# A change to a kernel

A Trainium2 kernel in raw Bass. Each change is traced through the code before it is run; then its result is given, and at the end why.

## The inputs

From the reference program:

~~~python
D_MODEL = 1024
BATCH = 1
SEQ = 1024
DEPTH = 2
GRID_W = 64
CTX_LEN = 256
HEAD_DIM = 64
ROPE_THETA = 10000.0
NORM_EPS = 1e-6
Q_BLOCK = 128
MIX_WIDTH = D_MODEL
A_HEADS = (MIX_WIDTH // 2) // (2 * HEAD_DIM)
A_QK = A_HEADS * 2 * HEAD_DIM
A_VDIM = 2 * HEAD_DIM
A_WIDTH = A_HEADS * A_VDIM
B_HEADS = (MIX_WIDTH // 2) // HEAD_DIM
B_WIDTH = B_HEADS * HEAD_DIM
NA_ROWS = 8
NA_COLS = 16
EVEN_IN = 2 * A_QK + A_WIDTH + 3 * B_WIDTH
C_HEADS = (MIX_WIDTH // 2) // HEAD_DIM
C_KV_HEADS = 2
C_REP = C_HEADS // C_KV_HEADS
C_Q = C_HEADS * HEAD_DIM
C_KV = C_KV_HEADS * HEAD_DIM
WINDOW = 128
D_HEADDIM = 64
D_INNER = MIX_WIDTH // 2
D_HEADS = D_INNER // D_HEADDIM
D_GROUPS = 2
D_HPG = D_HEADS // D_GROUPS
D_STATE = 128
D_CONV = 5
D_XBC = D_INNER + 2 * D_GROUPS * D_STATE
SSD_CHUNK = 128
ODD_IN = C_Q + 2 * C_KV + D_XBC + D_INNER + 2 * D_HEADS
N_EXPERTS = 16
EXPERT_FF = D_MODEL
CAPACITY_FACTOR = 2
~~~

The reference program's inputs, by name, type and shape:

~~~text
x: float32 [1, 1024, 1024]
c: float32 [1, 1024]
ctx: float32 [1, 256, 1024]
c_ctx: float32 [1024]
l0_w_mod: float32 [1024, 6144]
l0_b_mod: float32 [6144]
l0_g_pre_mix: float32 [1024]
l0_g_post_mix: float32 [1024]
l0_g_pre_ffn: float32 [1024]
l0_g_post_ffn: float32 [1024]
l0_w_in: float32 [1024, 3072]
l0_w_out: float32 [1024, 1024]
l0_lam_q1: float32 [64]
l0_lam_k1: float32 [64]
l0_lam_q2: float32 [64]
l0_lam_k2: float32 [64]
l0_subln_g: float32 [128]
l0_rpb: float32 [8, 15, 31]
l0_w_router: float32 [1024, 16]
l0_w_gate: float32 [16, 1024, 1024]
l0_w_up: float32 [16, 1024, 1024]
l0_w_down: float32 [16, 1024, 1024]
l1_w_mod: float32 [1024, 6144]
l1_b_mod: float32 [6144]
l1_g_pre_mix: float32 [1024]
l1_g_post_mix: float32 [1024]
l1_g_pre_ffn: float32 [1024]
l1_g_post_ffn: float32 [1024]
l1_w_in: float32 [1024, 2320]
l1_w_out: float32 [1024, 1024]
l1_sinks: float32 [8]
l1_conv_w: float32 [5, 1, 1024]
l1_conv_b: float32 [1024]
l1_a_log_f: float32 [8]
l1_a_log_b: float32 [8]
l1_dt_bias_f: float32 [8]
l1_dt_bias_b: float32 [8]
l1_d_skip: float32 [8]
l1_gnorm_g: float32 [512]
l1_w_router: float32 [1024, 16]
l1_w_gate: float32 [16, 1024, 1024]
l1_w_up: float32 [16, 1024, 1024]
l1_w_down: float32 [16, 1024, 1024]
~~~

## The kernel

This version passes the check below. Parts that the changes do not touch are left out, as marked.

~~~python
from contextlib import ExitStack
import math
import concourse.bass as bass
from concourse import mybir
F32 = mybir.dt.float32
I32 = mybir.dt.int32
U32 = mybir.dt.uint32
ALU = mybir.AluOpType
ACT = mybir.ActivationFunctionType
AX = mybir.AxisListType
P = 128
BANK = 512
D = 1024
KD = D // P
SEQ, CTX = 1024, 256
NTX, NTC = SEQ // P, CTX // P
NT = NTX + NTC
ROWS = SEQ + CTX
EPS = 1e-6
NEG = -1e30
E = 16
CAPX, CAPC = 2 * SEQ // E, 2 * CTX // E
HD = 64
START = 1
# ... lines 25 to 27 left out
    def __init__(self, nc, stack):
        self.nc, self.stack, self.ready, self.spent, self.count = nc, stack, [], [], 0
# ... lines 30 to 49 left out
    def __init__(self, nc, name):
        self.nc, self.name, self.stack, self.sems = nc, name, ExitStack(), []
    def __enter__(self):
        return self
    def sb(self, name, shape, dt=F32):
        return self.stack.enter_context(self.nc.sbuf_tensor(f"{self.name}_{name}", shape, dt))
    def ps(self, name, shape, dt=F32):
        return self.stack.enter_context(self.nc.psum_tensor(f"{self.name}_{name}_ps", shape, dt))
    def sem(self, name):
        s = Stage.signals.take()
        self.sems.append(s)
        return s
# ... lines 62 to 70 left out
    def __init__(self, nc, K, name, side=None):
        self.nc, self.K, self.name, self.side, self.stack = nc, K, name, side, ExitStack()
    def __enter__(self):
        return self
    def sb(self, name, shape, dt=F32):
        return self.stack.enter_context(self.nc.sbuf_tensor(f"{self.name}_{name}", shape, dt, side=self.side))
    def sem(self, name):
        return Stage.signals.take()
# ... lines 79 to 82 left out
    def __init__(self, eng, sem):
        self.eng, self.sem, self.before, self.base, self.n = eng, sem, 0, 0, 0
# ... lines 85 to 89 left out
        self.before, self.n, self.per = self.before + self.n, 0, per
# ... lines 91 to 95 left out
def after(eng, sem, value):
    if not isinstance(value, int) or value > 0:
        eng.wait_ge(sem, START + value)
# ... lines 99 to 102 left out
GROUPS = 4
# ... lines 104 to 109 left out
class ProjectAhead(Ahead):
    SLOTS = 4
    HALF = NT // 2
# ... lines 113 to 115 left out
        self.sources, self.g_pre = sources, g_pre
# ... lines 117 to 126 left out
    def load(self, sp):
        for i in range(2):
            sp.dma_start(self.xt[:, i], self.rows(self.ORDER[i])).then_inc(self.xt_in[i], 16)
        sp.dma_start(self.w[:, 0], self.w_rows[:, :, 0:BANK]).then_inc(self.w_sem[0], 16)
        for i in range(2, self.SLOTS):
            sp.dma_start(self.xt[:, i], self.rows(self.ORDER[i])).then_inc(self.xt_in[i], 16)
def modulation(nc, K, c, c_ctx, third, following):
    w_mod, b_mod, mod = third
# ... lines 135 to 141 left out
        turned = st.ps("turned", [P, GROUPS, P])
        cond_in, bias_in, exp_done, silu_done, acc_done, rows_done, turned_done, cleared, vec_done, step = (
            st.sem(n) for n in ("cond_in", "bias_in", "exp_done", "silu_done", "acc_done", "rows_done", "turned_done", "cleared", "vec_done", "step"))
# ... lines 145 to 198 left out
class RestOfModulation:
    SLOTS = 4
    def __init__(self, nc, st, K, rest, acc, name="mod", places=None, w_in=None):
        self.nc, self.rest, self.acc, self.gate = nc, rest, acc, K.gate
        self.steps = KD * len(rest)
# ... lines 204 to 209 left out
        self.bias_in, self.multiplied, self.added, self.stored = (st.sem(f"{name}_{n}") for n in ("bias_in", "multiplied", "added", "stored"))
        self.w_in = [st.sem(f"{name}_w_in{s}") for s in range(self.slots)] if w_in is None else w_in
    def load(self, eng, n):
        a, k = divmod(n, KD)
        if n >= self.slots:
            eng.wait_ge(self.multiplied, START + n - self.slots + 1)
        eng.dma_start(self.places[n % self.slots], self.rest[a][0][k * P:(k + 1) * P, :]).then_inc(self.w_in[n % self.slots], 16)
# ... lines 217 to 241 left out
    def __init__(self, nc, K, third):
        super().__init__(nc, K, "down_ahead")
        self.third = third
        self.wd = self.sb("wd", [P, 2, KD, BANK])
        flat = self.wd[:].rearrange("p h k n -> p (h k n)")
        self.places = [flat[:, s * THIRD:(s + 1) * THIRD] for s in range(RestOfModulation.SLOTS)]
        self.w_in = [self.sem(f"mod_w_in{s}") for s in range(len(self.places))]
    def load(self, eng):
        for n, place in enumerate(self.places):
            eng.dma_start(place, self.third[0][n * P:(n + 1) * P, :]).then_inc(self.w_in[n], 16)
# ... lines 252 to 257 left out
        sb, sem = self.sb, self.sem
# ... lines 259 to 263 left out
        self.rope_in, self.const_in, self.rope_done, self.t_done, self.t_out, self.dve_step, self.pool_step = (sem(n) for n in (
            "rope_in", "const_in", "rope_done", "t_done", "t_out", "dve_step", "pool_step"))
# ... lines 266 to 287 left out
        which, tiles = self.PREP[at]
# ... lines 289 to 296 left out
        which, tiles = self.PREP[at]
# ... lines 298 to 301 left out
def project(nc, K, begun, following, res, mod, w_in, proj, window_bias):
    ROUNDS = w_in.shape[1] // BANK
    SLOTS, ORDER, PAIRS = ProjectAhead.SLOTS, ProjectAhead.ORDER, ProjectAhead.HALF
    HALF, COLS = KD // 2, BANK // 2
# ... lines 306 to 309 left out
    with Stage(nc, "proj0") as st:
# ... lines 311 to 314 left out
        hT = st.sb("hT", [P, KD, ROWS])
# ... lines 316 to 320 left out
        X = [st.ps(f"x{s}", [P, BANK]) for s in range(2)]
        Z, W = st.ps("z", [P, BANK]), st.ps("w", [P, BANK])
        T = tp[0]
# ... lines 324 to 329 left out
        pool_step = st.sem("pool_step")
        stored = [st.sem(f"stored{s}") for s in range(2)]
# ... lines 332 to 335 left out
        def tokens(p, half):
            t = half * PAIRS + p
            return slice(t * P, (t + 1) * P)
# ... lines 339 to 389 left out
                def keep(b):
                    act.wait_ge(mm_done, START + b * STEPS + 1)
                    after(act, dve_out, 3 * b)
                    nc.scalar.activation(kept[:, 0], X[b % 2][:, left], ACT.Copy).then_inc(act_out, 1)
                    act.wait_ge(mm_done, START + b * STEPS + 2)
                    nc.scalar.activation(kept[:, 1], Z[:, left], ACT.Copy).then_inc(act_out, 1)
                    act.wait_ge(mm_done, START + b * STEPS + 3)
                    nc.scalar.activation(kept[:, 2], X[b % 2][:, left], ACT.Copy).then_inc(act_out, 1)
# ... lines 398 to 556 left out
        self.ident = stack.enter_context(nc.sbuf_tensor("ident", [P, P], F32))
# ... lines 558 to 561 left out
            filled = st.sem("filled")
# ... lines 563 to 581 left out
def differential_attention(nc, K, first, following, proj, layer_idx, out, rest):
# ... lines 583 to 587 left out
    SLOTS = 3
# ... lines 589 to 594 left out
        first, n = (0, NT) if t < NTX else (NTX, NTC)
# ... lines 596 to 604 left out
    with Stage(nc, "attn_a") as st:
# ... lines 606 to 624 left out
        S = [[st.ps(f"s{s}{m}", [P, BANK]) for m in range(2)] for s in range(2)]
        T = [st.ps(f"t{s}", [P, 4, P]) for s in range(2)]
        O = st.ps("o", [P, BANK])
        const_in, rope_done, t_done, t_out, q_in, k_in = first.const_in, first.rope_done, first.t_done, first.t_out, first.q_in, first.k_in
        (s_done, r_done, c_done, a_done, o_done, o_out, lam_sum, lam_exp, dve_step, pool_step) = (st.sem(n) for n in (
            "s_done r_done c_done a_done o_done o_out lam_sum lam_exp dve_step pool_step").split())
# ... lines 631 to 633 left out
        stored = [st.pool_sem(K, f"stored{s}") for s in range(2)]
# ... lines 635 to 702 left out
                def exp(n, m):
                    s, w = n % SLOTS, keys(n % NT)[1]
                    act.wait_ge(copied[m], START + chunk_at[n + 1])
                    if n >= SLOTS:
                        act.wait_ge(c_done, START + n - SLOTS + 1)
                    nc.scalar.activation(e[:, s, m, 0:w], e[:, s, m, 0:w], ACT.Exp, bias=nmx[:, s, m:m + 1], scale=-1.0,
                                         accum_out=sums[:, s, m:m + 1]).then_inc(exp_done[m], 1)
# ... lines 710 to 881 left out
    def __init__(self, nc, st, rpb, skewed, lines):
        self.nc, self.rpb, self.skewed, self.lines = nc, rpb, skewed, lines
        self.win = st.sb("win", [GRID, 2, 15 * GRID])
        self.mask = st.sb("mask", [GRID, GRID])
        self.zeroed, self.cleared, self.spread_done, self.masked, self.step = (
            st.sem(n) for n in ("zeroed", "cleared", "spread_done", "masked", "bias_step"))
        self.win_in, self.win_out = ([st.sem(f"{n}{s}") for s in range(2)] for n in ("win_in", "win_out"))
# ... lines 889 to 902 left out
        def load(h):
            if h >= 2:
                sp.wait_ge(self.win_out[h % 2], START + 16 * (h // 2))
            sp.dma_start(self.win[:, h % 2].rearrange("w (b c) -> w b c", c=GRID), skew[:, h * 15:(h + 1) * 15, 15:15 + GRID]).then_inc(self.win_in[h % 2], 16)
# ... lines 907 to 916 left out
        link = Link(pool, self.step)
        link(nc.gpsimd.memset(mask[:], 0.0))
        link(nc.gpsimd.affine_select(out=mask[:, 0:48], in_=mask[:, 0:48], compare_op=ALU.is_ge, fill=NEG,
                                     base=8, pattern=[[1, 48]], channel_multiplier=-1))
        link(nc.gpsimd.affine_select(out=mask[:, 16:64], in_=mask[:, 16:64], compare_op=ALU.is_ge, fill=NEG,
                                     base=7 - 16, pattern=[[-1, 48]], channel_multiplier=1))
# ... lines 923 to 928 left out
    def __init__(self, nc, K, proj):
        super().__init__(nc, K, "near_ahead")
        self.q, self.k = self.sb("q", [P, NT, P]), self.sb("k", [P, NT, P])
        self.qT, self.kT = self.sb("qT", [P, ROWS]), self.sb("kT", [P, ROWS])
        self.q_in, self.k_in = self.sem("q_in"), self.sem("k_in")
        self.rows = proj.rearrange("(t p) n -> p t n", p=P)
# ... lines 935 to 938 left out
    def __init__(self, nc, K, proj):
        super().__init__(nc, K, "band_ahead", side="right")
        self.q, self.k = self.sb("q", [P, NT, P]), self.sb("k", [P, NT, P])
        self.q_in, self.k_in = self.sem("q_in"), self.sem("k_in")
        self.rows = proj.rearrange("(t p) n -> p t n", p=P)
# ... lines 944 to 948 left out
    def __init__(self, nc, K, n, w_out, w_router, queries):
        super().__init__(nc, K, f"mix{n}_ahead", side="right")
        self.w_out, self.w_router = w_out, w_router
        self.turned = self.sb("turned", [P, KD // 2, queries])
        self.from_turned = range(4, 8) if n == 0 else range(0, 4)
        self.from_rows = range(0, 4) if n == 0 else range(4, 8)
        self.now = [k for k in range(KD) if n == 1 or k != 3]
        self.w = {k: self.sb(f"w{k}", [P, D]) for k in self.now}
        self.w_in = self.sem("w_in")
# ... lines 958 to 964 left out
    def load_weights(self, sp):
        for k in self.now:
            self.load_chunk(sp, k, self.w[k], self.w_in)
def local_attention(nc, K, kind, proj, lines=None, sinks=None, first=None, following=None):
# ... lines 969 to 975 left out
    SLOTS = 4
# ... lines 977 to 990 left out
        first, end = span(t)
# ... lines 992 to 1019 left out
    with Stage(nc, "attn_" + kind) as st:
# ... lines 1021 to 1036 left out
        S = [[st.ps(f"s{s}{m}", [P, BANK]) for m in range(2)] for s in range(2)]
        T = [st.ps(f"tr{s}", [P, 4, P]) for s in range(3)]
        O = st.ps("o", [P, 2, 2, P])
        (ready, s_done, r_done, rw_done, t_done, o_done, o_out, pool_step, dve_step, const_in) = (st.sem(n) for n in (
            "ready s_done r_done rw_done t_done o_done o_out pool_step dve_step const_in").split())
# ... lines 1042 to 1075 left out
        with nc.Block() as block:
# ... lines 1077 to 1161 left out
            def turned(eng, n, j):
# ... lines 1163 to 1166 left out
            def _(act):
                def exp(n, m):
# ... lines 1169 to 1278 left out
            def _(pe):
# ... lines 1280 to 1336 left out
                for n in range(ITEMS):
# ... lines 1338 to 1346 left out
                    turn_factor(n)
                    for which, tiles in prep_of(n):
# ... lines 1349 to 1355 stand in the diff
    PAIRS = tiles // 2
    SEQUENCE = [t for p in range(NTX // 2) for t in (p, p + NTX // 2)] + list(range(NTX, tiles))
    ORDER = list(first.from_turned) + list(first.from_rows)
    left, right = slice(0, BANK), slice(BANK, D)
    with Stage(nc, name) as st:
        turned, w, w_in = first.turned, dict(first.w), first.w_in
# ... lines 1362 to 1364 left out
        wr = st.sb("wr", [P, KD, E])
# ... lines 1366 to 1374 left out
        hT = st.sb("hT", [P, KD, P])
# ... lines 1376 to 1381 left out
        ms = st.sb("ms", [P, 2, 2])
        rs = st.sb("rs", [P, 2, 2])
# ... lines 1384 to 1402 stand in the diff
            return slice(SEQUENCE[n] * P, (SEQUENCE[n] + 1) * P)
        with nc.Block() as block:
            @block.sync
            def _(sp):
                def load(n):
                    slot, at = n % 2, tokens(n)
                    if n >= 2:
                        sp.wait_ge(to_done, START + n - 1)
                    sp.dma_start(ot[:, slot, :], mixed[at, ROWS0:ROWS0 + HALF * P]).then_inc(o_in[slot], 16)
# ... lines 1412 to 1425 left out
                sp.dma_start(gpost[:], row(g_post, D)).then_inc(vec_in, 16)
                sp.dma_start(g[:], columns(g_pre)).then_inc(vec_in, 16)
                load_residual(0)
                sp.dma_start(wr[:], first.w_router.rearrange("(k p) n -> p k n", p=P)).then_inc(wr_in, 16)
                load_residual(1)
                load(2)
                load(3)
                for n in range(2, tiles):
# ... lines 1434 to 1442 stand in the diff
                def rsqrt(n, which, done):
# ... lines 1444 to 1449 stand in the diff
                    pool.wait_ge(ms2, START + n + 1)
                    rsqrt(n, 1, rs2)
            @block.scalar
            def _(act):
                def keep(p, i, bank, step):
                    act.wait_ge(mm_done, START + STEPS * p + step + 1)
                    after(act, dve_out, 3 * p)
                    nc.scalar.activation(part[:, i], bank[:], ACT.Copy).then_inc(act_out, 1)
# ... lines 1458 to 1473 left out
                def scaled(n):
                    slot, at = n % 2, tokens(n)
                    act.wait_ge(rs2, START + n + 1)
                    if n >= 2:
                        act.wait_ge(n_out[slot], START + 16 * (n // 2))
                    nc.scalar.activation(xn[:, slot, :], xr[:, slot, :], ACT.Copy, scale=rs[:, slot, 1:2]).then_inc(xn_done, 1)
                    act.wait_ge(xn_done, START + n + 1)
                    act.dma_start(res[at, :], xr[:, slot, :]).then_inc(x_out[slot], 16)
                    act.dma_start(normed[at, :], xn[:, slot, :]).then_inc(n_out[slot], 16)
# ... lines 1483 to 1489 stand in the diff
                                                 scale=gain[:, cond, k:k + 1])
                    a.then_inc(ha, 1)
# ... lines 1492 to 1500 stand in the diff
                        square_y(c)
                        square_x(c)
                    keep(p, 0, X[p % 2], 0)
                    if p:
                        turned_normed(a)
# ... lines 1506 to 1522 stand in the diff
                    scaled(a + 2)
                a, c = tiles - 2, tiles - 1
# ... lines 1525 to 1537 stand in the diff
                link = Link(dve, dve_step)
                top, low = [w[k] for k in ORDER[:HALF]], [w[k] for k in ORDER[HALF:]]
                def turned_rows(n):
# ... lines 1541 to 1544 left out
                    dve.sem_inc(o_out, 1)
# ... lines 1546 to 1582 left out
                def summed(n):
# ... lines 1584 to 1586 left out
                    dve.wait_ge(x_in[slot], START + 16 * (n // 2 + 1))
                    nc.vector.scalar_tensor_tensor(xr[:, slot, :], tmp[:], rs[:, slot, 0:1], xr[:, slot, :], ALU.mult, ALU.add).then_inc(x_done, 1)
                def turned_normed(n):
                    cond = cond_of(n)
                    dve.wait_ge(tx_done, START + n + 1)
                    for k in range(4):
                        v = nc.vector.tensor_scalar(hT[:, k, :], TX[0][:, k, :], gain[:, cond, k:k + 1], shift[:, cond, k:k + 1],
                                                    ALU.mult, ALU.add)
                    v.then_inc(hv, 1)
                def affinities(n):
                    dve.wait_ge(l_done, START + n + 1)
                    nc.vector.tensor_reduce(nmx[:], L[:, 0:E], AX.X, ALU.max, negate=True).then_inc(mx_done, 1)
                    dve.wait_ge(ex_done, START + n + 1)
# ... lines 1600 to 1609 stand in the diff
                turned_rows(1)
                row_sums(0)
# ... lines 1612 to 1615 left out
                column_sums(3)
                dve.wait_ge(vec_in, START + 16 * (3 * conds + 2))
# ... lines 1618 to 1645 stand in the diff
                a, c = tiles - 2, tiles - 1
# ... lines 1647 to 1654 stand in the diff
            @block.tensor
            def _(pe):
                def turn_rows(n):
                    pe.wait_ge(o_in[n % 2], START + 16 * (n // 2 + 1))
# ... lines 1659 to 1708 left out
                    mm.then_inc(mm_done, 1)
                def turn_normed(n):
                    pe.wait_ge(xn_done, START + n + 1)
                    if n >= 1:
                        pe.wait_ge(hv, START + n)
                        pe.wait_ge(ha, START + n)
                    for k in range(KD):
                        mm = nc.tensor.transpose(TX[k // 4][:, k % 4, :], xn[:, n % 2, k * P:(k + 1) * P], K.ident[:])
                    mm.then_inc(tx_done, 1)
# ... lines 1718 to 1733 stand in the diff
                    step(p, 0)
                    if p:
                        turn_normed(a)
                    else:
                        turn_rows(1)
                    step(p, 1)
                    step(p, 2)
                    if p:
                        logits(a)
# ... lines 1743 to 1774 stand in the diff
        self.rval = st.sb("rval", [self.lanes, CAPX])
        self.ridf = st.sb("ridf", [self.lanes, CAPX])
        self.t = st.sb("t", [P, 6, E])
        self.first = st.sb("first", [P, E])
        self.weight = st.sb("weight", [P, E + 1])
        self.index = st.sb("index", [P, E + 1], I32)
        if with_ctx:
            self.strip = st.sb("strip", [P, 1])
            self.four = st.sb("four", [P, E])
            self.weight_c = st.sb("weight_c", [P, E + 1])
# ... lines 1785 to 1808 stand in the diff
            if j + 8 < CAPX:
                link(nc.vector.match_replace(work[:], val[:, j:j + 8], work[:], -1.0))
# ... lines 1811 to 1819 left out
        t, bank = self.t, self.bank
        first, second = self.lane(0), self.lane(1)
# ... lines 1822 to 1844 left out
class FrontAhead(Ahead):
    SLOTS = 3
    def __init__(self, nc, K, res, mod, last_mod, g_post, g_pre, w_in, conv_w, conv_b, a_logs, dt_biases):
        super().__init__(nc, K, "front_ahead", side="right")
        self.res, self.mod, self.last_mod, self.g_post, self.g_pre, self.conv_w, self.conv_b = res, mod, last_mod, g_post, g_pre, conv_w, conv_b
# ... lines 1850 to 1858 left out
        self.gate_in, self.vec_in, self.wk_in, self.cw_in, self.rate_in = (self.sem(n) for n in ("gate_in", "vec_in", "wk_in", "cw_in", "rate_in"))
        self.xt_in = [self.sem(f"xt_in{s}") for s in range(self.SLOTS)]
        self.w_sem = [self.sem(f"w_in{s}") for s in range(2)]
    def load(self, sp):
# ... lines 1863 to 1881 left out
class FinishAhead(Ahead):
    def __init__(self, nc, K, res, mod, g_post):
        super().__init__(nc, K, "finish_ahead", side="right")
        self.res, self.mod, self.g_post = res, mod, g_post
        self.x = self.sb("x", [P, NTX, D])
        self.gate, self.gpost = self.sb("gate", [P, D]), self.sb("gpost", [P, D])
        self.vec_in, self.x_in = self.sem("vec_in"), self.sem("x_in")
    def load(self, sp):
        sp.dma_start(self.gate[:], row(self.mod[0, 5 * D:6 * D], D)).then_inc(self.vec_in, 16)
# ... lines 1891 to 1903 stand in the diff
        wd = down.wd if down else st.sb("wd", [P, 2, KD, BANK])
# ... lines 1905 to 1916 left out
        TP = [st.ps(f"tp{h}", [P, 4, P]) for h in range(2)]
        Y = [st.ps(f"y{h}", [P, BANK]) for h in range(2)]
        conds = 2 if with_ctx else 1
        mods = 0
        if down:
            mods = 1
            gates_up = [w[:, h].rearrange("p k n -> p (k n)")[:, s * THIRD:(s + 1) * THIRD] for h in range(2) for w in (wg, wu) for s in range(2)]
            opening = RestOfModulation(nc, st, K, [down.third], Y[1], "opening", down.places, down.w_in)
# ... lines 1925 to 1933 left out
        if ends:
# ... lines 1935 to 1938 left out
            (gate_done, ms_done, rs_done, m_done, x_done, stored, row_done, row_ms, row_rs, row_gated, row_out, row_step) = (st.sem(n) for n in (
# ... lines 1940 to 1951 stand in the diff
        LC, YCS = P, 1
        def half_of(weights, e, h):
            return weights[bass.ds(e, 1), :, h * BANK:(h + 1) * BANK].rearrange("a (k p) n -> p (a k) n", p=P)
# ... lines 1955 to 1971 stand in the diff
                sp.dma_start(g[:], columns(g_pre)).then_inc(vec_in, 16)
# ... lines 1973 to 1989 stand in the diff
                        for n in range(h * HALF, (h + 1) * HALF):
                            closing.load(sp, n)
# ... lines 1992 to 2008 left out
            def _(pool):
                link = Link(pool, pool_step)
                def gather(e):
# ... lines 2012 to 2016 left out
                    pool.sem_inc(begun, 1)
                    pool.indirect_dma_start(xg[:], None, normed, bass.IndirectOffsetOnAxis(ap=ixg[:, 0:1], axis=0)).then_inc(g_done, 16)
                    if with_ctx:
                        pool.indirect_dma_start(xc[:], None, normed, bass.IndirectOffsetOnAxis(ap=ixgc[:, 0:1], axis=0)).then_inc(g_done, 16)
                def chosen(e):
                    link(nc.gpsimd.tensor_copy(ixs[:], choice.index[:, bass.ds(e, 1)]))
                    link(nc.gpsimd.tensor_copy(wt[:], choice.weight[:, bass.ds(e, 1)]))
                    if with_ctx:
# ... lines 2025 to 2036 stand in the diff
                        pool.sem_inc(begun, 1)
                        pool.indirect_dma_start(moe.rearrange("t (j c) -> (t j) c", j=4), bass.IndirectOffsetOnAxis(ap=ixsc[:, 0:1], axis=0), yc[:], None,
                                                compute_op=ALU.add).then_inc(s_done, 16)
                    pool.wait_ge(yv, START + e + mods + 1)
                    pool.wait_ge(ya, START + e + 1)
                    pool.sem_inc(begun, 1)
# ... lines 2043 to 2269 left out
class Kept:
    def __init__(self, nc, stack):
        def sb(name, shape):
            return stack.enter_context(nc.sbuf_tensor(f"kept_{name}", shape, F32))
        self.hT = sb("hT", [P, KD, ROWS])
# ... lines 2275 to 2279 left out
def front(nc, K, kept, first, res, proj, moe):
    SLOTS = FrontAhead.SLOTS
# ... lines 2282 to 2285 left out
    hT = kept.hT
    EARLY_M, EARLY_X = 7, 5
    with Stage(nc, "front") as st:
        xt, g, shift, gain, gpost, gate, wk, w, cw = (
            first.xt, first.g, first.shift, first.gain, first.gpost, first.gate, first.wk, first.w, first.cw)
        gate_in, vec_in, wk_in, cw_in, xt_in, w_sem = first.gate_in, first.vec_in, first.wk_in, first.cw_in, first.xt_in, first.w_sem
# ... lines 2292 to 2308 left out
        T = [tp[0][0], tp[0][1], tp[1][0]]
# ... lines 2310 to 2314 left out
        m_in, x_out = ([st.sem(f"{n}{t}") for t in range(NT)] for n in ("m_in", "x_out"))
        x_in = {t: st.sem(f"x_in{t}") for t in range(SLOTS, NT)}
# ... lines 2317 to 2322 left out
        stored = [st.sem(f"stored{s}") for s in range(4)]
# ... lines 2324 to 2326 left out
                def load(t):
                    sp.dma_start(m_of(t), moe[t * P:(t + 1) * P, :]).then_inc(m_in[t], 16)
                    if t >= SLOTS + EARLY_X:
                        sp.wait_ge(xn_done, START + t - SLOTS - EARLY_X + 1)
                        sp.wait_ge(x_out[t - SLOTS - EARLY_X], START + 16)
                    if t >= SLOTS:
                        sp.dma_start(x_of(t), res[t * P:(t + 1) * P, :]).then_inc(x_in[t], 16)
# ... lines 2334 to 2567 left out
def scan(nc, K, kept, w_in, proj, d_skip, gnorm_g, rope, out, following):
# ... lines 2569 to 2581 left out
    seen, ends = {}, {}
# ... lines 2583 to 2589 left out
    with Stage(nc, "scan") as st:
# ... lines 2591 to 2601 left out
        ex = st.sb("ex", [P, 2, H8, P])
# ... lines 2603 to 2618 left out
        ST, OF, YD, F = (st.ps(n, [P, BANK]) for n in ("st", "of", "yd", "f"))
# ... lines 2620 to 2646 left out
        with nc.Block() as block:
# ... lines 2648 to 2707 left out
            def _(act):
# ... lines 2709 to 2727 left out
                def filled(f):
# ... lines 2729 to 2763 left out
            def _(dve):
# ... lines 2765 to 2806 left out
                def normed(j):
# ... lines 2808 to 2891 left out
def trunk(nc, t, out):
    def dram(name, shape, dt=F32):
        return nc.dram_tensor(name, shape, dt, kind="Internal").ap()
    res = dram("res", (ROWS, D))
# ... lines 2896 to 2902 stand in the diff
    rope = (t["rope_cos"], t["rope_sin"])
    with ExitStack() as stack, nc.allow_non_contiguous_dma(reason="vectors are spread over the partitions, and weights read in column blocks"):
        Stage.signals = Signals(nc, stack)
        K = Constants(nc, stack)
        first, *rest = thirds([(t[f"l{n}_w_mod"], t[f"l{n}_b_mod"], mods[n]) for n in range(2)])
        for n in range(2):
            layer = {name[3:]: ap for name, ap in t.items() if name.startswith(f"l{n}_")}
            with_ctx = n == 0
            tiles = NT if with_ctx else NTX
            if n == 0:
# ... lines 2913 to 2920 left out
                mix_ahead = MixAhead(nc, K, n, layer["w_out"], layer["w_router"], ROWS)
                with near_ahead:
                    local_attention(nc, K, "near", projs[n], lines=lines, first=near_ahead, following=mix_ahead)
            else:
                with ExitStack() as shared:
                    kept = Kept(nc, shared)
                    with following:
                        front(nc, K, kept, following, res, projs[n], moe)
                    band_ahead = BandAhead(nc, K, projs[n])
                    scan(nc, K, kept, layer["w_in"], projs[n], layer["d_skip"], layer["gnorm_g"], rope, mixed, band_ahead)
                mix_ahead = MixAhead(nc, K, n, layer["w_out"], layer["w_router"], SEQ)
# ... lines 2932 to 2948 stand in the diff
_INS = (["x", "c", "ctx", "c_ctx"] + [f"l{n}_{name}" for n in range(2) for name in _COMMON]
# ... lines 2950 to 2970 left out
~~~

## The check

Each version is built for the chip and then run in the instruction-level simulator with its race detector on. The run must end, and the outputs must be finite and agree with the reference within bounds. A version can fail by a data race, a semaphore race, a deadlock, NaN or inf, wrong values, a read of memory that it has not written, or a refusal by the build. The simulator fills memory that was never written with NaN and refuses most reads of bytes that still belong to an earlier tile.

## Change 1, to the kernel above

~~~diff
--- before.py
+++ after.py
@@ -1349,7 +1349,7 @@
                         prepare(n // NQ + 1, which, tiles, turn_at[n + 1] - 1)
                     for j in range(turns):
                         weigh_values(n, j)
-def mix_out(nc, name, K, first, tiles, mixed, mod, g_post, g_pre, res, normed, affinity, down=None):
+def mix_out(nc, name, K, first, tiles, mixed, mod, g_post, g_pre, res, normed, moe, listed, down=None):
     HALF = KD // 2
     ROWS0 = first.from_rows[0] * P
     STEPS = 7
@@ -1384,19 +1384,27 @@
         nmx = st.sb("nmx", [P, 1])
         ex = st.sb("ex", [P, E])
         es = st.sb("es", [P, 1])
-        af = st.sb("af", [E, 2, P])
+        zero = st.sb("zero", [P, D])
+        strips = st.sb("strips", [P, P])
+        pick = st.sb("pick", [P, E])
         TO = st.ps("to", [P, HALF, P])
         TX = [st.ps(f"tx{h}", [P, 4, P]) for h in range(2)]
         X = [st.ps(f"x{s}", [P, BANK]) for s in range(2)]
         Z, W = st.ps("z", [P, BANK]), st.ps("w", [P, BANK])
         L = st.ps("l", [P, BANK])
         (wr_in, late_in, vec_in, vec_done, to_done, o_out, mm_done, act_out, dve_out, cols_done, sums_done, ms1, rs1, r_done, x_done, ms2, rs2, xn_done, tx_done, hv, ha,
-         l_done, mx_done, ex_done, aff_done, at_done, af_done, dve_step, pool_step) = (st.sem(n) for n in (
+         strips_done, strips_out, l_done, mx_done, ex_done, aff_done, at_done, af_done, filled, zeros_in, dve_step, pool_step) = (st.sem(n) for n in (
              "wr_in late_in vec_in vec_done to_done o_out mm_done act_out dve_out cols_done sums_done ms1 rs1 r_done x_done ms2 rs2 xn_done tx_done hv ha "
-             "l_done mx_done ex_done aff_done at_done af_done dve_step pool_step").split())
-        o_in, x_in, x_out, n_out, a_out = ([st.sem(f"{n}{s}") for s in range(2)] for n in ("o_in", "x_in", "x_out", "n_out", "a_out"))
+             "strips_done strips_out l_done mx_done ex_done aff_done at_done af_done filled zeros_in dve_step pool_step").split())
+        o_in, x_in, x_out, n_out = ([st.sem(f"{n}{s}") for s in range(2)] for n in ("o_in", "x_in", "x_out", "n_out"))
         conds = 2 if tiles == NT else 1
-        A = L
+        STRIPS = 4
+        rows_moe = tiles * P
+        def strip_of(j):
+            return slice(32 * j, 32 * j + E)
+        def listed_at(n):
+            group, tile = divmod(SEQUENCE[n], NTX // 2)
+            return listed.lane(group), slice(tile * P, (tile + 1) * P)
         def cond_of(n):
             return SEQUENCE[n] // NTX
         def tokens(n):
@@ -1434,9 +1442,14 @@
                     load_residual(n)
                     if n + 2 < tiles:
                         load(n + 2)
+                    if n == 3:
+                        sp.wait_ge(filled, START + 1)
+                        for t in range(rows_moe // P):
+                            sp.dma_start(moe[t * P:(t + 1) * P, :], zero[:]).then_inc(zeros_in, 16)
                     if n == 3 and down:
                         down.load(sp)
                 st.renew(sp)
+                sp.wait_ge(zeros_in, START + 16 * (rows_moe // P))
             @block.gpsimd
             def _(pool):
                 link = Link(pool, pool_step)
@@ -1444,6 +1457,8 @@
                     at = ms[:, n % 2, which:which + 1]
                     link(nc.gpsimd.tensor_tensor(at, at, K.eps[:, 0:1], ALU.add))
                     nc.gpsimd.tensor_tensor(rs[:, n % 2, which:which + 1], at, K.neg_half[:, 0:1], ALU.pow).then_inc(done, 1)
+                nc.gpsimd.memset(zero[:], 0.0).then_inc(filled, 1)
+                nc.gpsimd.memset(listed.work[:], -1.0).then_inc(filled, 1)
                 for n in range(tiles):
                     pool.wait_ge(ms1, START + n + 1)
                     rsqrt(n, 0, rs1)
@@ -1483,7 +1498,7 @@
                 def turned_normed(n):
                     cond = cond_of(n)
                     if n == 0:
-                        act.wait_ge(vec_done, START + conds * 2)
+                        act.wait_ge(vec_done, START + conds * 2 + 1)
                     act.wait_ge(tx_done, START + n + 1)
                     for k in range(4, KD):
                         a = nc.scalar.activation(hT[:, k, :], TX[1][:, k - 4, :], ACT.Identity, bias=shift[:, cond, k:k + 1],
@@ -1492,9 +1507,10 @@
                 def exp(n):
                     act.wait_ge(mx_done, START + n + 1)
                     nc.scalar.activation(ex[:], L[:, 0:E], ACT.Exp, bias=nmx[:], accum_out=es[:]).then_inc(ex_done, 1)
-                def store_affinity(n):
-                    act.wait_ge(af_done, START + n + 1)
-                    act.dma_start(affinity[:, tokens(n)], af[:, n % 2, :]).then_inc(a_out[n % 2], 16)
+                def copy_strips(n):
+                    act.wait_ge(strips_done, START + n + 1)
+                    after(act, l_done, n)
+                    nc.scalar.activation(strips[:], L[:, 2 * P:3 * P], ACT.Copy).then_inc(strips_out, 1)
                 for p in range(PAIRS):
                     a, c = 2 * p - 2, 2 * p - 1
                     if p:
@@ -1506,17 +1522,17 @@
                         scaled(c)
                     keep(p, 1, Z, 2)
                     if p:
-                        exp(a)
+                        copy_strips(a)
                         turned_normed(c)
                     keep(p, 2, X[p % 2], 3)
                     if p:
-                        store_affinity(a)
+                        exp(a)
                     square_y(a + 2)
                     if p:
-                        exp(c)
+                        copy_strips(c)
                     square_x(a + 2)
                     if p:
-                        store_affinity(c)
+                        exp(c)
                     last_quarter(p)
                     if p == PAIRS - 1:
                         square_y(c + 2)
@@ -1525,13 +1541,13 @@
                 square_x(c)
                 turned_normed(a)
                 scaled(c)
+                copy_strips(a)
+                turned_normed(c)
                 exp(a)
-                turned_normed(c)
-                store_affinity(a)
+                copy_strips(c)
                 exp(c)
-                store_affinity(c)
                 for slot in range(2):
-                    for stored in (x_out, n_out, a_out):
+                    for stored in (x_out, n_out):
                         act.wait_ge(stored[slot], START + 16 * tiles // 2)
             @block.vector
             def _(dve):
@@ -1600,10 +1616,15 @@
                     link(nc.vector.reciprocal(es[:], es[:]))
                     nc.vector.tensor_scalar(ex[:], ex[:], es[:], None, ALU.mult).then_inc(aff_done, 1)
                 def turned_affinity(n):
+                    lane, at = listed_at(n)
+                    if n == 0:
+                        dve.wait_ge(filled, START + 2)
                     dve.wait_ge(at_done, START + n + 1)
-                    if n >= 2:
-                        dve.wait_ge(a_out[n % 2], START + 16 * (n // 2))
-                    nc.vector.tensor_copy(af[:, n % 2, :], A[0:E, P:2 * P]).then_inc(af_done, 1)
+                    nc.vector.tensor_copy(listed.work[lane, at], L[0:E, P:2 * P]).then_inc(af_done, 1)
+                nc.vector.memset(L[:, 2 * P:3 * P], 0.0).then_inc(vec_done, 1)
+                link(nc.vector.tensor_tensor(pick[:], K.ident[:, 0:E], K.ident[:, 32:32 + E], ALU.add))
+                for j in range(2, STRIPS):
+                    link(nc.vector.tensor_tensor(pick[:], pick[:], K.ident[:, 32 * j:32 * j + E], ALU.add))
                 dve.wait_ge(w_in, START + 16 * (7 if w_late else 12))
                 column_sums(0)
                 turned_rows(0)
@@ -1618,28 +1639,30 @@
                 for c in range(conds):
                     nc.vector.scalar_tensor_tensor(gain[:, c, :], gain[:, c, :], 1.0, g[:], ALU.add, ALU.mult).then_inc(vec_done, 1)
                     nc.vector.tensor_tensor(gate[:, c, :], gate[:, c, :], gpost[:], ALU.mult).then_inc(vec_done, 1)
-                dve.wait_ge(vec_done, START + conds * 2)
+                dve.wait_ge(vec_done, START + conds * 2 + 1)
+                dve.sem_inc(vec_done, 1)
                 for p in range(PAIRS):
                     a, c = 2 * p - 2, 2 * p - 1
                     if p:
                         gated(c)
                         summed(c)
                         turned_normed(a)
+                        if p >= 2:
+                            turned_affinity(c - 2)
                     quarter(p, 2 * p, left, W, 1, 0, 1)
                     if p:
+                        turned_normed(c)
                         affinities(a)
-                        turned_normed(c)
-                        turned_affinity(a)
                     quarter(p, 2 * p, right, Z, 4, 2, 3)
                     if p + 1 < PAIRS:
                         turned_rows(2 * p + 2)
                     gated(2 * p)
                     if p:
-                        affinities(c)
+                        turned_affinity(a)
                     quarter(p, 2 * p + 1, right, X[p % 2], 5, 1, 3)
                     summed(2 * p)
                     if p:
-                        turned_affinity(c)
+                        affinities(c)
                     if p + 1 < PAIRS:
                         turned_rows(2 * p + 3)
                         row_sums(p + 1)
@@ -1647,8 +1670,9 @@
                 gated(c)
                 summed(c)
                 turned_normed(a)
+                turned_affinity(a - 1)
+                turned_normed(c)
                 affinities(a)
-                turned_normed(c)
                 turned_affinity(a)
                 affinities(c)
                 turned_affinity(c)
@@ -1718,16 +1742,21 @@
                 def logits(n):
                     if n == 0:
                         pe.wait_ge(wr_in, START + 16)
+                        pe.wait_ge(vec_done, START + conds * 2 + 2)
                     pe.wait_ge(hv, START + n + 1)
                     pe.wait_ge(ha, START + n + 1)
+                    after(pe, strips_out, n)
+                    for k in range(KD):
+                        mm = nc.tensor.matmul(L[strip_of(k % STRIPS), 2 * P:3 * P], wr[:, k, :], hT[:, k, :], start=(k < STRIPS), stop=(k >= KD - STRIPS))
+                    mm.then_inc(strips_done, 1)
+                def sum_strips(n):
+                    pe.wait_ge(strips_out, START + n + 1)
                     if n >= 1:
                         pe.wait_ge(af_done, START + n)
-                    for k in range(KD):
-                        mm = nc.tensor.matmul(L[:, 0:E], hT[:, k, :], wr[:, k, :], start=(k == 0), stop=(k == KD - 1))
-                    mm.then_inc(l_done, 1)
+                    nc.tensor.matmul(L[:, 0:E], strips[:], pick[:], start=True, stop=True).then_inc(l_done, 1)
                 def turn_affinity(n):
                     pe.wait_ge(aff_done, START + n + 1)
-                    nc.tensor.transpose(A[0:E, P:2 * P], ex[:], K.ident[:]).then_inc(at_done, 1)
+                    nc.tensor.transpose(L[0:E, P:2 * P], ex[:], K.ident[:]).then_inc(at_done, 1)
                 turn_rows(0)
                 for p in range(PAIRS):
                     a, c = 2 * p - 2, 2 * p - 1
@@ -1743,32 +1772,44 @@
                         turn_normed(c)
                     step(p, 3)
                     if p:
-                        turn_affinity(a)
+                        sum_strips(a)
                     step(p, 4)
                     if p:
+                        turn_affinity(a)
                         logits(c)
                     if p + 1 < PAIRS:
                         turn_rows(2 * p + 2)
                     step(p, 5)
                     if p:
-                        turn_affinity(c)
+                        sum_strips(c)
                     if p + 1 < PAIRS:
                         turn_rows(2 * p + 3)
                     step(p, 6)
+                    if p:
+                        turn_affinity(c)
                 a, c = tiles - 2, tiles - 1
                 turn_normed(a)
                 logits(a)
                 turn_normed(c)
+                sum_strips(a)
+                logits(c)
                 turn_affinity(a)
-                logits(c)
+                sum_strips(c)
                 turn_affinity(c)
-class Choice:
+class Listed(Ahead):
     HALF = SEQ // 2
     LANES = 32
-    def __init__(self, nc, st, K, with_ctx, affinity, bank):
-        self.nc, self.K, self.with_ctx, self.affinity = nc, K, with_ctx, affinity
+    def __init__(self, nc, K, n, with_ctx):
+        super().__init__(nc, K, f"listed{n}")
         self.lanes = (2 if with_ctx else 1) * self.LANES + E
-        self.work = st.sb("work", [self.lanes, self.HALF])
+        self.work = self.sb("work", [self.lanes, self.HALF])
+    def lane(self, group):
+        return slice(group * self.LANES, group * self.LANES + E)
+class Choice:
+    HALF = Listed.HALF
+    def __init__(self, nc, st, K, with_ctx, listed, bank):
+        self.nc, self.K, self.with_ctx = nc, K, with_ctx
+        self.lanes, self.work, self.lane = listed.lanes, listed.work, listed.lane
         self.val = st.sb("val", [self.lanes, CAPX])
         self.idx = st.sb("idx", [self.lanes, CAPX], U32)
         self.idf = st.sb("idf", [self.lanes, CAPX])
@@ -1785,24 +1826,12 @@
             self.index_c = st.sb("index_c", [P, E + 1], I32)
             self.index_four = st.sb("index_four", [P, E + 1], I32)
         self.bank = bank[:].rearrange("p a b -> p (a b)")[:, 0:4 * self.lanes].rearrange("p (a n) -> p a n", a=4)
-        self.a_in, self.padded, self.sorted, self.turned, self.chosen, self.weighed = (
-            st.sem(n) for n in ("a_in", "padded", "sorted", "turned", "chosen", "weighed"))
-    def lane(self, group):
-        return slice(group * self.LANES, group * self.LANES + E)
-    def load(self, sp):
-        sp.wait_ge(self.padded, START + 1)
-        for h in range(2):
-            sp.dma_start(self.work[self.lane(h), :], self.affinity[:, h * self.HALF:(h + 1) * self.HALF]).then_inc(self.a_in, 16)
-        if self.with_ctx:
-            sp.dma_start(self.work[self.lane(2), 0:CTX], self.affinity[:, SEQ:ROWS]).then_inc(self.a_in, 16)
+        self.sorted, self.turned, self.chosen, self.weighed = (st.sem(n) for n in ("sorted", "turned", "chosen", "weighed"))
     def begin(self, dve, link):
-        link(self.nc.vector.memset(self.work[:], -1.0))
-        dve.sem_inc(self.padded, 1)
         for j in range(4 if self.with_ctx else 0):
             link(self.nc.vector.memset(self.strip[j * CAPC:(j + 1) * CAPC, :], float(j)))
     def select(self, dve, link):
         nc, work, val, idx, idf = self.nc, self.work, self.val, self.idx, self.idf
-        dve.wait_ge(self.a_in, START + 16 * (3 if self.with_ctx else 2))
         for j in range(0, CAPX, 8):
             link(nc.vector.max(val[:, j:j + 8], work[:]))
             link(nc.vector.max_index(idx[:, j:j + 8], val[:, j:j + 8], work[:]))
@@ -1891,13 +1920,12 @@
         sp.dma_start(self.gpost[:], row(self.g_post, D)).then_inc(self.vec_in, 16)
         for t in range(NTX):
             sp.dma_start(self.x[:, t, :], self.res[t * P:(t + 1) * P, :]).then_inc(self.x_in, 16)
-def experts(nc, name, K, with_ctx, affinity, normed, mod, g_pre, w_gate, w_up, w_down, moe, following, out=None, down=None, last_third=None):
+def experts(nc, name, K, with_ctx, listed, normed, mod, g_pre, w_gate, w_up, w_down, moe, following, out=None, down=None, last_third=None):
     N = CAPX + (CAPC if with_ctx else 0)
     HALF = 4
     M_SLOTS = 4
     BEHIND = 2
     ends = out is not None
-    rows_out = ROWS if with_ctx else SEQ
     with Stage(nc, name) as st:
         wg = st.sb("wg", [P, 2, KD, BANK])
         wu = st.sb("wu", [P, 2, KD, BANK])
@@ -1940,12 +1968,12 @@
                 "gate_done ms_done rs_done m_done x_done stored row_done row_ms row_rs row_gated row_out row_step").split())
             m_in = [st.sem(f"m_in{s}") for s in range(M_SLOTS)]
             rows_in, placed = st.pool_sem(K, "rows_in"), st.pool_sem(K, "placed")
-        (vec_in, vec_done, zeroed, zeros_in, ixs_in, tp_done, xv, xa, xcd, gu_done, sil_done, hid_done,
+        (vec_in, vec_done, ixs_in, tp_done, xv, xa, xcd, gu_done, sil_done, hid_done,
          y_done, yv, ya, yc_done, yc_out, act_step, dve_step) = (st.sem(n) for n in (
-             "vec_in vec_done zeroed zeros_in ixs_in tp_done xv xa xcd gu_done sil_done hid_done "
+             "vec_in vec_done ixs_in tp_done xv xa xcd gu_done sil_done hid_done "
              "y_done yv ya yc_done yc_out act_step dve_step").split())
         begun, pool_step = st.sem("begun"), st.sem("pool_step")
-        choice = Choice(nc, st, K, with_ctx, affinity, TP[0])
+        choice = Choice(nc, st, K, with_ctx, listed, TP[0])
         g_done, s_done = st.pool_sem(K, "g_done"), st.pool_sem(K, "s_done")
         w_in = {n: [st.sem(f"{n}_in{h}") for h in range(2)] for n in ("wg", "wu", "wd")}
         IX = 32 if with_ctx else 16
@@ -1955,17 +1983,15 @@
         with nc.Block() as block:
             @block.sync
             def _(sp):
-                def load_weights(e):
+                def load_gates_up(e):
                     for h in range(2):
                         sp.wait_ge(gu_done, START + e * 8 + HALF * (h + 1))
                         sp.dma_start(wg[:, h], half_of(w_gate, e, h)).then_inc(w_in["wg"][h], 16)
                         sp.dma_start(wu[:, h], half_of(w_up, e, h)).then_inc(w_in["wu"][h], 16)
-                    if down and isinstance(e, int):
-                        sp.wait_ge(opening.multiplied, START + opening.steps)
+                def load_down(e):
                     for h in range(2):
                         sp.wait_ge(y_done, START + e * 2 + (2 if with_ctx else h + 1))
                         sp.dma_start(wd[:, h], half_of(w_down, e, h)).then_inc(w_in["wd"][h], 16)
-                choice.load(sp)
                 for c in range(conds):
                     sp.dma_start(shift[:, c, :], columns(mod[c, 3 * D:4 * D])).then_inc(vec_in, 16)
                     sp.dma_start(gain[:, c, :], columns(mod[c, 4 * D:5 * D])).then_inc(vec_in, 16)
@@ -1973,17 +1999,16 @@
                 if down:
                     for n in range(opening.slots, opening.steps):
                         opening.load(sp, n)
-                sp.wait_ge(zeroed, START + 1)
-                for t in range(rows_out // P):
-                    sp.dma_start(moe[t * P:(t + 1) * P, :], y[:]).then_inc(zeros_in, 16)
-                load_weights(0)
-                if ends:
-                    following.load(sp)
+                load_gates_up(0)
                 if down:
+                    sp.wait_ge(opening.multiplied, START + opening.steps)
                     opening.store(sp)
-                    following.load(sp)
+                sp.wait_ge(tp_done, START + 1)
+                load_down(0)
+                following.load(sp)
                 with sp.Fori(0, E - 1) as e:
-                    load_weights(e + 1)
+                    load_gates_up(e + 1)
+                    load_down(e + 1)
                 if not ends:
                     for h in range(2):
                         sp.wait_ge(gu_done, START + E * KD + HALF * (h + 1))
@@ -2025,12 +2050,9 @@
                         link(nc.gpsimd.tensor_copy(ixsc[:], choice.index_four[:, bass.ds(e, 1)]))
                         link(nc.gpsimd.tensor_copy(wtc[:], choice.weight_c[0:LC, bass.ds(e, 1)]))
                     pool.sem_inc(ixs_in, 1)
-                pool.wait_ge(vec_done, START + 1)
-                nc.gpsimd.memset(y[:], 0.0).then_inc(zeroed, 1)
                 pool.wait_ge(choice.chosen, START + 1)
                 gather(0)
                 pool.wait_ge(choice.weighed, START + 1)
-                pool.wait_ge(zeros_in, START + 16 * (rows_out // P))
                 def scatter(e):
                     if with_ctx:
                         pool.wait_ge(yc_out, START + e * YCS + YCS)
@@ -2896,7 +2918,6 @@
     normed = dram("normed", (ROWS, D))
     mixed = dram("mixed", (ROWS, D))
     moe = dram("moe", (ROWS, D))
-    affinity = dram("affinity", (E, ROWS))
     mods = [dram(f"mod{n}", (2, 6 * D)) for n in range(2)]
     projs = [dram(f"proj{n}", (ROWS, t[f"l{n}_w_in"].shape[1])) for n in range(2)]
     skewed, lines = dram("skewed", (GRID * (BIASES * LINE + 1),)), dram("lines", (GRID, BIASES * GRID))
@@ -2932,17 +2953,18 @@
                 local_attention(nc, K, "band", projs[n], sinks=layer["sinks"], first=band_ahead, following=mix_ahead)
             with ExitStack() as over:
                 down = over.enter_context(DownAhead(nc, K, rest[2])) if with_ctx else None
+                listed = over.enter_context(Listed(nc, K, n, with_ctx))
                 with ExitStack() as aheads:
                     if n == 1:
                         aheads.enter_context(band_ahead)
                     aheads.enter_context(mix_ahead)
-                    mix_out(nc, f"mix{n}", K, mix_ahead, tiles, mixed, mods[n], layer["g_post_mix"], layer["g_pre_ffn"], res, normed, affinity, down)
+                    mix_out(nc, f"mix{n}", K, mix_ahead, tiles, mixed, mods[n], layer["g_post_mix"], layer["g_pre_ffn"], res, normed, moe, listed, down)
                 if n == 0:
                     following = FrontAhead(nc, K, res, mods[1], mods[0], layer["g_post_ffn"], *(t[f"l1_{v}"] for v in ("g_pre_mix", "w_in", "conv_w", "conv_b")),
                                            (t["l1_a_log_f"], t["l1_a_log_b"]), (t["l1_dt_bias_f"], t["l1_dt_bias_b"]))
                 else:
                     following = FinishAhead(nc, K, res, mods[n], layer["g_post_ffn"])
-                experts(nc, f"experts{n}", K, with_ctx, affinity, normed, mods[n], layer["g_pre_ffn"],
+                experts(nc, f"experts{n}", K, with_ctx, listed, normed, mods[n], layer["g_pre_ffn"],
                         layer["w_gate"], layer["w_up"], layer["w_down"], moe, following, None if with_ctx else out[0], down, rest[3])
 _COMMON = ["w_mod", "b_mod", "g_pre_mix", "g_post_mix", "g_pre_ffn", "g_post_ffn", "w_in", "w_out",
            "w_router", "w_gate", "w_up", "w_down"]
~~~

### Trace

1. Hunks in order.
 - `mix_out` takes `moe, listed` in place of `affinity`.
 - Buffers: `af` goes; SBUF `zero`, `strips`, `pick` arrive. Semaphores `strips_done`, `strips_out`, `filled`, `zeros_in` arrive; `a_out` goes. `A = L` goes; bank `L` stays.
 - sync: zeros to `moe` at n == 3, final wait on `zeros_in`.
 - gpsimd: memsets of `zero` and `listed.work`.
 - scalar: `vec_done` target plus 1; `copy_strips` reads `L[:, 2P:3P]`; the affinity store goes.
 - vector: memset of part of `L`, building of `pick`, copy into `listed.work`, new order of calls.
 - tensor: `logits` writes four strips of `L`, `sum_strips` writes `L[:, 0:E]`; `af_done` moves to `sum_strips`; new order.
 - `Listed` owns `work`; `Choice` loses load, padding and `a_in`.
 - `experts`: zeroing of `moe` goes, weight loads are split and reordered.
 - `trunk`: the `affinity` DRAM tensor goes and `listed` is opened.

2. `vec_done` counts. The memset of `L` gives 1. With conds = 2, the loop gives 4 more, so 5. vector waits for `START + conds * 2 + 1` = 5 above START, then `dve.sem_inc(vec_done, 1)` makes 6. scalar waits for 5, tensor for 6. With conds = 1 the numbers are 3 and 4. All increments above START come from one engine, and its `sem_inc` follows its wait for the others, so no target can be met by a different set. Closed.

3. `pick`: is it complete before `sum_strips(0)` reads it? Three `link` calls write it. `link` receives an instruction already built, and the old `link(memset)` followed by `dve.sem_inc(self.padded, 1)` fits a wait after each instruction; the body is left out. The sixth `vec_done` increment follows in vector order, and `logits(0)` waits for it. The values are right: row 32j+i has a one in column i, so `strips.T @ pick` sums the four strips per token, [128, 16].

4. `strips`: are partitions 16..31 of each quadrant defined? The matmul has M = 16, and the memset put 0 into all 128 partitions of columns 256..383. The Trainium skill's PSUM page says the inactive partitions keep their data, so zeros are copied. `start=(k < STRIPS)` clears bits of one quadrant only; k = 4..7 adds in the same quadrant before any other `start`. k = 0 and k = 4 share strip 0. The arithmetic is right.

5. `listed.work`. `filled` reaches 2 after both Pool memsets; `turned_affinity(0)` waits for `START + 2`, and sync needs only the first for `zero`. Tile t = 9 gives group 1 and tile 1 by `divmod(9, 8)`; with NTX // 2 = 4 the divisor is really 4, so t = 9 gives group 2, tile 1, columns 128..255, and t = 7 gives group 1, tile 3. That agrees with HALF = 512. Lanes 64..79 are inside 80. The operands are PSUM to SBUF on vector, which is legal, with fp32 start partitions 0, 32, 64.

6. Order of calls for `turned_affinity`: at p = 1, a = 0; at p = 2, c-2 = 1 and then a = 2; the tail gives a-1, a, c. Indices run without a gap. Can it deadlock? `sum_strips(c)` needs `af_done` = c, which comes from `turned_affinity(a)`, before vector's step-5 quarter; that needs `turn_affinity(a)`, earlier on tensor. `turn_affinity(c)` comes after step 6, and `affinities(c)` needs only `exp(c)`, ahead of scalar's last quarter. No cycle appears in the printed lines.

7. `L` is one 2 KiB bank holding the strips (columns 256..383), the logits (0..15) and the turned affinities (128..255). Which accesses by different engines are unordered? Take the main loop, p = 1, a = 0, c = 1. tensor issues `turn_affinity(0)` and then `logits(1)`. The waits of `logits(1)` are `hv` = 2, `ha` = 2 and `strips_out` = 1. None is an `af_done`. vector's `turned_affinity(0)` waits for `at_done` = 1 and then reads `L[0:E, P:2 * P]`. `hv` = 2 was given by `turned_normed(c)`, which vector runs before `affinities(a)` and well before `turned_affinity(a)`. So the write of strip 0, `L[0:16, 256:384]`, has no order against the read of `L[0:16, 128:256]`. The bytes are disjoint, but bank and quadrant are the same.

8. Does another wait close this? `ha` = 2 comes from scalar, which does not wait for `af_done`. `sum_strips(c)` waits for `af_done`, but it follows `logits(c)`. The old code had `pe.wait_ge(af_done, START + n)` inside `logits`, so each write of the bank came after the last read. That cover is now lost for the strips.

9. The tail, a = 8, c = 9 for n = 0. tensor: `sum_strips(8)`, then `logits(9)`, then `turn_affinity(8)`. scalar: `copy_strips(8)`, `turned_normed(9)`, `exp(8)`. vector: `turned_normed(9)`, `affinities(8)`. `logits(9)` needs `hv` = 10, `ha` = 10, `strips_out` = 9, all given before `exp(8)` starts. `exp(8)` reads `L[:, 0:E]` in all four quadrants, and the maximum in `affinities(8)` reads it too; the strips write quadrants 0 to 3. `ha` = 10 releases `logits(9)` on tensor just where scalar goes on to `exp(8)`, so overlap is likely in time as well.

10. A third pair: scalar's `copy_strips(c)` reads `L` after `strips_done`, and vector's `turned_affinity(a)` reads it after `at_done`; nothing orders these two. The skill's PSUM page counts a scalar read with a vector read of one bank and quadrant as a collision, disjoint columns included.

11. `strips` itself: `copy_strips(n)` waits for `l_done` = n, so the previous `sum_strips` has finished reading. `hT`: `tx_done` of the next tile may precede `logits`' end, but `turn_normed(c)` stands after `logits(a)` on tensor, which the skill's TensorE page keeps in program order. Closed.

12. `moe`: zeros are awaited by sync at the end of `mix_out`, before `experts`. `y` loses its memset; its later writers are left out. `load_down(0)` after `tp_done` needs only the gather and its transposes; no printed line makes these need `wd`. New SBUF use is about 5.6 KiB in the mix stage, and the total cannot be formed.

13. Weighing: values, counts and indices hold. The fault is steps 7, 9 and 10: unordered accesses of bank `L` by tensor, scalar and vector, in the same quadrants, present in every pair after the first and in the tail. It does not depend on hidden waits inside the printed functions `logits`, `exp` and `copy_strips`. What remains open is whether the detector judges by bank or only by bytes. The forecast is a PSUM bank conflict.

Verdict before the run: it fails with a data race (chance of passing: 36 in 100).

### Result

The version failed with a data race.

~~~text
PsumBankConflict: PSUM bank conflict (core 0): DVE READ(mix0_l_ps) and the earlier Activation READ(mix0_l_ps) both use PSUM bank 7, partitions 0-31, and nothing orders them: the earlier instruction is Activation instruction #808 and engine DVE is only synchronized with Activation instructions through #806.
Prior Instruction I-10175 : ACT Activation wait:S[signal46]>=2 out=[dt.float32@mix0_strips_set:[[128, 128], [1, 128]]] in=[dt.float32@mix0_l_ps_set+256:[[512, 128], [1, 128]], 0, 1, 0] func=ActivationFunctionType.Copy  update:S[signal45]++1
Current Instruction I-10528 : DVE TensorCopy wait:S[signal50]>=2 out=[dt.float32@listed0_work_set:[[512, 16], [1, 128]]] in=[dt.float32@mix0_l_ps_set+128:[[512, 16], [1, 128]]]  update:S[signal51]++1
~~~

## Trying a fix

Step 10 found this fault. Activation I-10175 is `copy_strips` (`mix0_l_ps_set+256`), DVE I-10528 is `turned_affinity` (`+128` into `listed0_work_set`), in bank 7, partitions 0-31; DVE knows Activation through #806, not #808. Restoring the `af_done` wait to `logits` also closes steps 7 and 9.

~~~diff
--- before.py
+++ after.py
@@ -1655,9 +1655,9 @@
                         affinities(a)
                     quarter(p, 2 * p, right, Z, 4, 2, 3)
+                    if p:
+                        turned_affinity(a)
                     if p + 1 < PAIRS:
                         turned_rows(2 * p + 2)
                     gated(2 * p)
-                    if p:
-                        turned_affinity(a)
                     quarter(p, 2 * p + 1, right, X[p % 2], 5, 1, 3)
                     summed(2 * p)
@@ -1747,4 +1747,6 @@
                     pe.wait_ge(ha, START + n + 1)
                     after(pe, strips_out, n)
+                    if n >= 1:
+                        pe.wait_ge(af_done, START + n)
                     for k in range(KD):
                         mm = nc.tensor.matmul(L[strip_of(k % STRIPS), 2 * P:3 * P], wr[:, k, :], hT[:, k, :], start=(k < STRIPS), stop=(k >= KD - STRIPS))
@@ -1752,6 +1754,4 @@
                 def sum_strips(n):
                     pe.wait_ge(strips_out, START + n + 1)
-                    if n >= 1:
-                        pe.wait_ge(af_done, START + n)
                     nc.tensor.matmul(L[:, 0:E], strips[:], pick[:], start=True, stop=True).then_inc(l_done, 1)
                 def turn_affinity(n):
@@ -1793,6 +1793,6 @@
                 turn_normed(c)
                 sum_strips(a)
+                turn_affinity(a)
                 logits(c)
-                turn_affinity(a)
                 sum_strips(c)
                 turn_affinity(c)
~~~

Each `logits(n)` now follows the last read for tile n-1, so one chain orders all accesses of `L`. The wait alone would deadlock: `turned_rows(2 * p + 2)` likely needs `turn_rows`, which stands behind `logits(c)`. Hence `turned_affinity(a)` moves ahead of it, and the tail turns a before `logits(c)`. No buffer or count changes. Hidden waits, and faults in `experts` that the first hid, keep a pass likely but not certain. Chance of passing: 70 in 100.

The patched version passed the check.

The pass confirms that one chain through `af_done` satisfies the detector; this version was not run on a chip. It cures the fault, but `logits(c)` can no longer overlap the copy in `turned_affinity(a)` or, in the tail, tile a's softmax; in the loop `logits(c)` already stood behind `turn_affinity(a)`, which waits for that softmax. That the wait alone would deadlock was guessed from left-out lines for the loop; the printed tail proves it, with `logits(c)` ahead of `turn_affinity(a)`. `after(pe, strips_out, n)` is implied. No run tested a hunk alone.

## Why change 1 failed

The message and the Trainium skill's PSUM page give the rule: different engines on one bank and quadrant need an order, two reads of disjoint columns included. Before the change, `logits` itself waited for `af_done`, so nothing of tile n entered `L` until tile n-1 had left it.

A chip would be harmed whenever the reads overlap: the page measured an error and wrong data for ScalarE reads with VectorE reads (this kernel on a chip: not run).

The trace in hindsight. The verdict before the run was right, and step 10 names the reported pair exactly.

Step 6 is false in "`affinities(c)` needs only `exp(c)`": it first waits for `l_done`, so for `sum_strips(c)`. Step 5's `divmod(9, 8)` is corrected within that step to divisor 4. Step 12 is false in "needs only the gather and its transposes": `load_down(0)` also waits for `y_done`, which does not bear on the fault.

Step 7 proves only that the write does not wait for the read. The reverse order may come from `turned_rows(2 * p + 2)`, whose body is partly left out, so that pair is open in the failing version. Step 9's tail pair does stand unordered in the printed lines; the run did not report it. The patched version orders both: the strips stay in `L`, and `logits` waits until the previous tile's last read is over. Step 3 rested on the unseen `link`. The result settles that the detector judges by bank and partitions.

To carry over. When a change gives a PSUM bank a new region, or moves a wait that ordered its accesses, check every pair of accesses by different engines to one quadrant of that bank for an order, two reads of disjoint columns included.
